# A change to a kernel

A Trainium2 kernel in raw Bass. Each change is traced through the code before it is run; then its result is given, and at the end why.

## The inputs

From the reference program:

~~~python
D_MODEL = 1024
BATCH = 1
SEQ = 512
DEPTH = 2
GRID_W = 64
CTX_LEN = 256
HEAD_DIM = 64
BLOCK = 128
EPS = 1e-6
ROPE_THETA = 10000.0
NEG_INF = -1e30
A_HEADS = 4
A_KV_HEADS = 2
WINDOW = 128
B_HEADS = 4
B_Q_RANK = 192
B_KV_RANK = 128
B_NOPE = 64
B_ROPE = 32
B_V = 64
C_HEADS = 4
C_QK = 32
C_V = 64
D_HEADS = 4
D_KV_HEADS = 2
N_EXPERTS = 16
CAPACITY_FACTOR = 2
D_EXPERT = 1024
A_COLS = A_HEADS * HEAD_DIM + 2 * A_KV_HEADS * HEAD_DIM
B_COLS = B_Q_RANK + B_KV_RANK + B_ROPE
C_COLS = 4 * C_HEADS * C_QK + C_HEADS * C_V
D_COLS = D_HEADS * HEAD_DIM + 2 * D_KV_HEADS * HEAD_DIM
IN_COLS = A_COLS + B_COLS + C_COLS + D_COLS
COL_SPLITS = (A_COLS, A_COLS + B_COLS, A_COLS + B_COLS + C_COLS)
MIX_WIDTH = A_HEADS * HEAD_DIM + B_HEADS * B_V + C_HEADS * C_V + D_HEADS * HEAD_DIM
kernel_name = "hybrid_parallel_heads_diffusion_block"
_drawn_inputs = setup_inputs
def setup_inputs(seed: int = 0) -> dict:
    key = jax.random.key(seed)
    ks = jax.random.split(key, 24)
    D, L = D_MODEL, DEPTH
    def nrm(i, shape, s):
        return jax.random.normal(ks[i], shape, jnp.float32) * s
    def gain(i, shape):
        return 1.0 + nrm(i, shape, 0.02)
    return {
        "x": nrm(0, (BATCH, SEQ, D), 1.0),
        "c": nrm(1, (BATCH, D), 1.0),
        "ctx": nrm(2, (BATCH, CTX_LEN, D), 1.0),
        "c_ctx": nrm(3, (D,), 1.0),
        "w_mod": nrm(4, (L, D, 6 * D), 0.5 * D ** -0.5),
        "b_mod": nrm(5, (L, 6 * D), 0.02),
        "g_attn": gain(6, (L, D)),
        "g_ffn": gain(7, (L, D)),
        "w_in": nrm(8, (L, D, IN_COLS), D ** -0.5),
        "a_sink": nrm(9, (L, A_HEADS), 0.5),
        "b_q_norm": gain(10, (L, B_Q_RANK)),
        "b_w_uq": nrm(11, (L, B_Q_RANK, B_HEADS * (B_NOPE + B_ROPE)), B_Q_RANK ** -0.5),
        "b_kv_norm": gain(12, (L, B_KV_RANK)),
        "b_w_ukv": nrm(13, (L, B_KV_RANK, B_HEADS * (B_NOPE + B_V)), B_KV_RANK ** -0.5),
        "c_lambda": nrm(14, (L, 4, C_QK), 0.1),
        "c_subln": gain(15, (L, C_V)),
        "d_q_norm": gain(16, (L, HEAD_DIM)),
        "d_k_norm": gain(17, (L, HEAD_DIM)),
        "w_out": nrm(18, (L, MIX_WIDTH, D), MIX_WIDTH ** -0.5),
        "w_router": nrm(19, (L, D, N_EXPERTS), D ** -0.5),
        "w_gate": nrm(20, (L, N_EXPERTS, D, D_EXPERT), D ** -0.5),
        "w_up": nrm(21, (L, N_EXPERTS, D, D_EXPERT), D ** -0.5),
        "w_down": nrm(22, (L, N_EXPERTS, D_EXPERT, D), D_EXPERT ** -0.5),
        "g_final": gain(23, (D,)),
    }
def setup_inputs(seed=0):
    import zlib
    import numpy as np
    out = dict(_drawn_inputs(seed))
    spreads = {}
    factors = {'g_attn': 8.0,
     'g_ffn': 5.832,
     'a_sink': 8.0,
     'b_q_norm': 8.0,
     'b_w_uq': 2.691,
     'b_kv_norm': 8.0,
     'c_lambda': 2.997,
     'c_subln': 8.0,
     'd_q_norm': 8.0,
     'd_k_norm': 8.0,
     'g_final': 2.905}
    for name, (base, spread) in spreads.items():
        noise = np.random.default_rng([zlib.crc32(name.encode()), seed]).standard_normal(out[name].shape)
        drawn = base * np.exp(spread * noise) if base else spread * noise
        out[name] = __import__('jax').numpy.asarray(drawn.astype(out[name].dtype))
    for name, factor in factors.items():
        out[name] = (out[name] * factor).astype(out[name].dtype)
    return out
~~~

## The kernel

This version passes the check below. Parts that the changes do not touch are left out, as marked.

~~~python
import math
from contextlib import ExitStack
import concourse.bass as bass
import numpy as np
from concourse import mybir
f32 = mybir.dt.float32
f32r = mybir.dt.float32r
u32 = mybir.dt.uint32
ALU = mybir.AluOpType
ACT = mybir.ActivationFunctionType
AX = mybir.AxisListType
P = 128
D, L = 1024, 2
KD = D // P
CTX, LAT = 256, 512
TC, TL = CTX // P, LAT // P
TT = TC + TL
NTOK = CTX + LAT
EPS = 1e-6
NEG = -1e30
GRID_W = 64
HD = 64
B_NOPE, B_ROPE, B_QR, B_KVR = 64, 32, 192, 128
B_QK = B_NOPE + B_ROPE
C_QK = 32
IN_COLS = 2144
NE, FE = 16, 1024
CAP_L, CAP_C = 2 * LAT // NE, 2 * CTX // NE
QUAD = 4
NQ = NE // QUAD
SECTIONS = [("B", 512, B_QR, 352), ("A", 0, 256, 512), ("C2", 1376, 0, 256), ("D", 1632, 256, 512),
            ("C1", 864, 256, 512)]
STEPS = [(sec, t) for sec in range(len(SECTIONS)) for t in range(TT)]
NSTEP = len(STEPS)
SLOTS = 20
SCALE = [HD ** -0.5] * 4 + [B_QK ** -0.5] * 4 + [C_QK ** -0.5] * 8 + [HD ** -0.5] * 4
KTILE = [0] * 4 + [1, 2, 3, 4] + [5] * 4 + [6] * 4 + [7] * 4
LAST_SLOT = [0, 1, 2, 3, 4, 5, 6, 7, 9, 11, 13, 15, 16, 17, 18, 19]
TURNS = len(LAST_SLOT)
VCOL = [0] * 4 + [128, 128, 256, 256] + [384, 384, 512, 512] + [640] * 4
LAG = 3
OT_AT, OP_AT, QT_AT = (3,), (5, 8), (12, 14, 16)
def keys_of(t, slot):
    if t < TC:
        return list(range(TC))
    if slot < 4:
        b = t - TC
        return list(range(TC)) + [TC + j for j in range(max(b - 1, 0), min(b + 1, TL - 1) + 1)]
    return list(range(TT))
def runs_of(kt):
    runs = []
    for n, k in enumerate(kt):
        if runs and runs[-1][0] + runs[-1][2] == k * P and n % 4:
            runs[-1][2] += P
        else:
            runs.append([k * P, n * P, P])
    return runs
# ... lines 58 to 76 left out
    last = len(tiles) - 1
    plan.append((None, None, None, [("T", last, 0), ("O", last, 0), ("O", last, 1)], None))
    return plan
def uses_act(sec, t):
    return not (SECTIONS[sec][0] == "C1" and t >= TC)
def uses_dve(sec, t):
    name = SECTIONS[sec][0]
    return name in ("B", "D") or (name in ("A", "C1") and t >= TC)
ACT_DONE = np.cumsum([uses_act(*s) for s in STEPS])
DVE_DONE = np.cumsum([uses_dve(*s) for s in STEPS])
def k_jobs(tau):
    out = []
    if 0 <= tau < NSTEP and SECTIONS[STEPS[tau][0]][0] in ("A", "C1", "D"):
        out.append(tau)
    if 0 <= tau - 2 < TT:
        out.append(tau - 2)
    return out
MOD_CHUNKS = [(l, r, k) for l in range(L) for r in range(3) for k in range(KD)]
MOD_AT = {(1 + 3 * g + i // 4, 2 * (i % 4) + 1): KD + g * KD + i for g in range(3 * L - 1) for i in range(KD)}
MOD_STEP = {n: at for at, n in MOD_AT.items()}
MOD_T_AT = {1 + 3 * g + 2: g + 1 for g in range(3 * L - 1)}
MOD_ADD_AT = {1 + 3 * g + 1: g + 1 for g in range(3 * L - 1)}
MOD_SLOTS = 3
K_ORDER = [j for tau in range(NSTEP + 3) for j in k_jobs(tau)]
def jobs_of_quad(with_ctx):
    tiles = list(range(TT)) if with_ctx else list(range(TC, TT))
    out = [("H", f) for f in range(KD)] + [("G", k) for k in range(KD)]
    return out + [("C", (t, h)) for h in range(2) for t in tiles]
COMBINE_BANKS = (6, 7, 0, 1, 2)
def stage_of(st):
    return (0, 0, 1, 1, 0, 0, 1, 1, 2, 2, 2, 2)[st], (0, 0, 0, 0, 1, 1, 1, 1, 0, 0, 1, 1)[st], st % 2
def jobs_through_values(plan, i):
    n = 3
    for _, _, _, jobs, _ in plan:
        for j in jobs:
            n += 1
            if j == ("T", i, 0):
                return n
def backbone_program(nc, A, out):
    ctx = ExitStack()
    with ctx:
        def sb(name, cols, dt=f32, rows=P):
            return ctx.enter_context(nc.sbuf_tensor(name, [rows, cols], dt))
        def sem(name):
            return ctx.enter_context(nc.semaphore(name))
        def view(tensor, p0, n, col, *dims):
            w = tensor.shape[1]
            return bass.AP(tensor, p0 * w + col, [[w, n], *[list(d) for d in dims]])
        X = sb("X", TT * D)
        ident = sb("ident", P)
        iota = sb("iota", LAT)
        mask = sb("mask", 2 * P)
        modrow = sb("modrow", L * 3 * 512)
# ... lines 130 to 152 left out
        kk = sb("kk", 8)
        LI = sb("LI", 16)
        LG = sb("LG", 16)
        AR = 36864
        arena_at = nc.sbuf_base
        ar = sb("arena", AR)
        assert nc.sbuf_base == arena_at + 4 * AR
        LAMP = 22528
        M_RING = 6144
        FIN, FJ = 4096, 2048
        XN, HT0, WIN, PX = 0, 17664, 23808, 32000
        JUNK, T1, T2, T0 = PX, PX + 1024, PX + 1408, PX + 1792
        T1, T2, T0 = PX + 1024, PX + 1536, PX + 2048
        KN = PX + 2560
        BN = PX + 3328
        KR = PX + 3648
        CQT, CKVT = PX + 3744, PX + 4000
        SQ = PX + 4128
        KT, VV, QN = 0, 6144, 10752
        QNW = 1152
        MS1, MS2 = QN + 640, 5 * NTOK
        QN_AT = {"A": 0, "B": 256, "C1": 640, "D": 896}
        QT, WOUT, PB, OS = 17664, 23808, 32000, 22784
        PT = (32000 + 3072, 32000 + 3840, OS + 256)
        RING, SLOT = 0, 2048
        SW = (384, 256)
        RSTAGES = (2, 3)
        def places(l):
            at, p = RSTAGES[l] * QUAD * SLOT, {}
            for name, cols in (("XST", KD * SW[l]), ("HID", SW[l] // P * D), ("HIDT", KD * SW[l]), ("XG", SW[l] // P * D),
                               ("STL", 2 * LAT + (CTX if l == 0 else 0))):
                p[name] = at
                at += cols
# ... lines 186 to 189 left out
            at = RSTAGES[l] * QUAD * SLOT
            n = NTOK if l == 0 else LAT
            for name, cols in (("XN2", n * KD), ("HT2", n * KD), ("AFF", LAT), ("VAL", 64), ("DUP", 2 * P), ("LGT", NTOK),
                               ("PRB", TT * NE), ("LG4", TT * NE)):
                p[name] = at
# ... lines 195 to 197 left out
            return p
        idx = sb("idx", 64, u32)
        LIU = sb("LIU", 12, u32)
        pwa, pwr = sb("pwa", 8), sb("pwr", 8)
        TMP = 36608
        tmp = ar[:, TMP:TMP + 256]
        psS = [ctx.enter_context(nc.psum_tensor(f"psS{i}", [P, 1024], f32)) for i in range(2)]
        psT = ctx.enter_context(nc.psum_tensor("psT", [P, 1024], f32))
        psO = ctx.enter_context(nc.psum_tensor("psO", [P, 512], f32))
        psM = ctx.enter_context(nc.psum_tensor("psM", [P, 512], f32))
        BANKS = [(psS[0], 0), (psS[0], 512), (psS[1], 0), (psS[1], 512), (psT, 0), (psT, 512), (psO, 0), (psM, 0)]
        def bank(b, p0=0, n=P, col=0, w=512):
            t, c = BANKS[b]
            return t[p0:p0 + n, c + col:c + col + w]
        def bankv(b, p0, n, col, *dims):
            t, c = BANKS[b]
            return view(t, p0, n, c + col, *dims)
        s_const, s_x, s_bm = sem("consts_loaded"), sem("tokens_loaded"), sem("bias_loaded")
        s_bm0 = sem("bias_cleared")
# ... lines 217 to 228 left out
        def sems(l, names):
            return {n: sem(f"{n}_{l}") for n in names.split()}
        Z = [sems(l, "sq xn ht htev htevd gt gtev win0 win1 proj pact pdve dsq bsq bn bt btev bs bsa bsd kn kpe kt "
                     "S nb P Cn mixed T PTa PTd O Og mj me fxn_sq fxn fht fhtev fhtevd wused st jp ja jg jd silu prod y qd xg want gt0") for l in range(L)]
        once = {n: sem(n) for n in "wb wo qz lg lgev lt pe_ex prb at dup dupT ffn_done xready".split()}
        for z in Z:
            z.update(once)
        s_w = [sem(f"ring_slot{i}") for i in range(12)]
        def slot_filled(l, q, st, e):
            n = RSTAGES[l]
            base = 96 + 384 * l if st % n < 2 else 0
            return s_w[st % n * QUAD + e], q * (16 * 12 // n) + (base + 16 * (st // n + 1))
        block = ctx.enter_context(nc.Block())
        PLANS = [attention_plan(list(range(TT))), attention_plan(list(range(TC, TT)))]
        TILES = [list(range(TT)), list(range(TC, TT))]
        NCONST = 7 + 12 * L
        rows = nc.dram_tensor("normed_rows", (NTOK, D), f32).ap()
        FP = [places(l) for l in range(L)]
        stl_r, yh_r, yl_r = (nc.alloc_sbuf_tensor_at(name, [P, cols], f32r, offset=arena_at + 4 * FP[0][at])
                             for name, cols, at in (("selection_r", 2 * LAT + CTX, "STL"), ("output_high", 3 * D, "YH"),
                                                    ("output_low", 3 * D, "YL")))
        gfin = ar[:, XN:XN + D]
        @block.sync
        def _(sp):
            def load(dst, src, s, columns=False):
                sp.dma_start(dst, src, allow_slow_non_contiguous=columns).then_inc(s, 16)
            load(X[:, 0:TC * D].rearrange("p (t d) -> p t d", t=TC), A["ctx"][0].rearrange("(t p) d -> p t d", p=P), s_x)
            load(X[:, TC * D:].rearrange("p (t d) -> p t d", t=TL), A["x"][0].rearrange("(t p) d -> p t d", p=P), s_x)
# ... lines 257 to 333 left out
                        m, hf, kh = stage_of(st)
                        w = A[("w_gate", "w_up", "w_down")[m]][l]
                        sp.wait_ge(z["wused"], q * 12 + (st + 1))
                        for e in range(QUAD):
                            slot = st % RSTAGES[l] * QUAD + e
                            load(ar[:, RING + slot * SLOT:RING + (slot + 1) * SLOT].rearrange("p (k n) -> p k n", k=4),
                                 w[bass.ds(q * QUAD + e, 1), kh * 512:(kh + 1) * 512, hf * 512:(hf + 1) * 512]
                                 .rearrange("e (k p) n -> p (e k) n", p=P), s_w[slot])
            sp.wait_ge(Z[L - 1]["ffn_done"], L)
            F = FP[L - 1]
            load(gfin, A["g_final"].partition_broadcast(P), s_x)
            for t in range(TL):
                sp.wait_ge(s_fin, t + 1)
                load(out[0, t * P:(t + 1) * P, :], ar[:, FIN + t * D:FIN + (t + 1) * D], s_out)
            sp.wait_ge(s_out, 16 * TL)
        PBANKS = (2, 3)
        POWS = [1 + 2 * TT + len(TILES[l]) + 1 for l in range(L)]
        @block.gpsimd
        def _(pool):
# ... lines 353 to 355 left out
            def powers(n):
                nonlocal done
                base = done
                with pool.Fori(0, n) as i:
                    pool.wait_ge(s_pin, i + (base + 1))
                    nc.gpsimd.tensor_tensor(pw[:, 8:16], pw[:, 0:8], pw[:, 16:24], ALU.pow).then_inc(s_pout, 1)
                done += n
            for l in range(L):
# ... lines 364 to 369 left out
                powers(len(TILES[l]) + 1)
                nx, F = SW[l] // P, FP[l]
                pool.wait_ge(s_xd, 16 * (l * TT + len(TILES[l])))
                for q in range(NQ):
# ... lines 374 to 382 left out
        def _(pe):
            def mm(o, lhsT, rhs, start=True, stop=True):
                return nc.tensor.matmul(o, lhsT, rhs, start=start, stop=stop)
            def tr(o, in_, n=P):
                return nc.tensor.transpose(o, in_, ident[0:n, 0:n])
# ... lines 388 to 402 left out
            def mod_transpose(g):
                pe.wait_ge(s_mrow, g + 1)
                for t in range(4):
                    last = tr(bank(2, col=t * P, w=P), modrow[:, g * 512 + t * P:g * 512 + (t + 1) * P])
                last.then_inc(s_mT, 1)
            for n in range(KD):
                mod_mult(n)
            for l in range(L):
                z = Z[l]
                def gates(sec, sent, banks, which=range(4)):
                    for n in which:
                        s, jj = n // 2, n % 2
                        j = 2 * (sec % 2) + jj
                        mm(bank(banks[n]), view(ident, 0, P, 32 * j + s, (0, P)),
                           modrow[:, l * 1536 + sec // 2 * 512:l * 1536 + sec // 2 * 512 + 512]).then_inc(z[sent], 1)
# ... lines 418 to 429 left out
                def job(kind, i, r):
                    nonlocal mj
                    t = tiles[i]
                    first = kind == "Q" and i == 0
                    b = 7 - r if first else 7
                    if not first:
                        pe.wait_ge(z["me"], mj)
                    qn = QN + t * QNW
                    if kind == "Q":
                        blocks = [[("A", 0, P), ("A", P, P), ("C1", 0, P), ("C1", P, P)],
                                  [("B", 96 * h, 96) for h in range(4)], [("D", 0, P), ("D", P, P)]][r]
                        for c, (name, a, w) in enumerate(blocks):
                            a += qn + QN_AT[name]
                            last = tr(bank(b, 0, w, c * P, P), ar[:, a:a + w])
                    elif kind == "T":
                        pe.wait_ge(z["Cn"], i + 1)
                        for c in range(2):
                            a = OS + c * P
                            last = tr(bank(b, col=c * P, w=P), ar[:, a:a + P])
                    else:
                        if i == 0 and r == 0:
                            pe.wait_ge(z["wo"], 80 * (l + 1))
                        pe.wait_ge(z["Og"], 4 * (i + 1))
                        for k in range(KD):
                            a = WOUT + k * D + r * 512
                            last = mm(bank(b), ar[:, qn + k * P:qn + (k + 1) * P], ar[:, a:a + 512], k == 0, k == KD - 1)
                    last.then_inc(z["mj"], 1)
                    mj += 1
                pe.wait_ge(z["htev"], TT)
                pe.wait_ge(z["htevd"], TT)
                NB = PBANKS[l]
                for tau in range(NSTEP + 4):
# ... lines 462 to 504 left out
                                   j == 0, j == 1)
                        mm(bank(7), ar[:, CKVT:CKVT + P], wukv[:, :]).then_inc(z["bs"], 1)
                    if tau == NSTEP:
                        pe.wait_ge(z["pact"], int(ACT_DONE[NSTEP - TT - 1]))
                        pe.wait_ge(z["pdve"], int(DVE_DONE[NSTEP - TT - 1]))
                        pe.wait_ge(z["bsd"], TT)
                        pe.wait_ge(z["bsa"], TT)
                        job("Q", 0, 1)
                        job("Q", 0, 2)
                    for i in k_jobs(tau - 1):
                        n = K_ORDER.index(i)
                        name = SECTIONS[STEPS[i][0]][0]
                        pe.wait_ge(z["kn"], n + 1)
                        if n >= 2:
                            pe.wait_ge(z["kt"], n - 1)
                        kb = KN + n % 2 * 384
                        if name == "B":
                            for h in range(4):
                                last = tr(bank(3 + n % 2, 0, 96, h * P, P), ar[:, kb + h * 96:kb + (h + 1) * 96])
# ... lines 524 to 587 left out
                F = FP[l]
# ... lines 589 to 617 left out
                for t in tl:
                    last = tr(bank(2 + t // 4, col=t % 4 * P, w=P), ar[:, F["LGT"] + t * P:F["LGT"] + (t + 1) * P])
                last.then_inc(z["lt"], 1)
                pe.wait_ge(z["prb"], l + 1)
                for t in tl:
# ... lines 623 to 629 left out
                JL = jobs_of_quad(wc)
                NJ = len(JL)
                W = SW[l]
                NX = W // P
                nact, ndve = KD, NJ - KD
                def read(q, n):
                    if JL[n][0] == "G":
                        pe.wait_ge(z["ja"], q * nact + (n - KD + 1 + KD // 2))
                    else:
                        pe.wait_ge(z["jd"], q * ndve + sum(k != "G" for k, _ in JL[:n + 1]))
# ... lines 640 to 706 left out
                def quad(q, final):
# ... lines 708 to 739 left out
                    for n in range(16, NJ):
                        if (n - 16) % half == 0:
                            pe.wait_ge(z["y"], q * 2 + ((n - 16) // half + 1))
                        small(q, n)
                with pe.Fori(0, NQ - 1) as q:
# ... lines 745 to 749 left out
        def _(act):
            def a_(o, i, f=ACT.Copy, **kw):
                return nc.scalar.activation(o, i, f, **kw)
# ... lines 753 to 757 left out
            for l in range(L):
                z = Z[l]
                if l == 0:
                    act.wait_ge(s_x, 16 * 2)
                    for t in range(TT):
                        if t:
                            act.wait_ge(z["sq"], t)
                        a_(ar[:, JUNK:JUNK + D], X[:, t * D:(t + 1) * D], ACT.Square, accum_out=ss[:, t:t + 1]).then_inc(z["sq"], 1)
                tiles = TILES[l]
                mj = 0
                def job(kind, i, r):
                    nonlocal mj
                    t = tiles[i]
                    mj += 1
                    if kind == "O":
                        return
                    if kind == "Q" and i < 2 and r != 1:
                        act.wait_ge(z["qz"], 2 * l + i + 1)
                    act.wait_ge(z["mj"], mj)
                    b = 7 - r if kind == "Q" and i == 0 else 7
                    qt = QT + i % 2 * SLOTS * P
                    if kind == "T":
                        a = QN + t * QNW + 4 * P
                        last = a_(ar[:, a:a + 256], bank(b, w=256))
                    elif r == 1:
                        last = a_(ar[0:96, qt + 4 * P:qt + 8 * P], bank(b, 0, 96, 0, 512))
                    else:
                        s0 = 0 if r == 0 else 16
                        for j in range(2):
                            last = a_(view(ar, 64 * j, 64, qt + (s0 + j) * P, (2 * P, 2), (1, P)),
                                      bankv(b, 64 * j, 64, 0, (P, 2), (1, P)))
                        if r == 0:
                            for j in range(4):
                                last = a_(view(ar, 32 * j, 32, qt + (8 + j) * P, (4 * P, 2), (1, P)),
                                          bankv(b, 32 * j, 32, 256, (P, 2), (1, P)))
                    last.then_inc(z["me"], 1)
                for t in range(TT):
# ... lines 795 to 804 left out
                for tau in range(NSTEP + 4):
                    if tau < NSTEP and uses_act(*STEPS[tau]):
# ... lines 807 to 812 left out
                        if name == "B":
                            if t:
                                act.wait_ge(z["bsq"], 2 * t if l == 0 else 2 * t - min(t, TC))
                            if not noq:
                                a_(ar[:, JUNK:JUNK + B_QR], bank(b, w=B_QR), ACT.Square, accum_out=ss[:, 6:7]).then_inc(z["bsq"], 1)
                            a_(ar[:, JUNK + 256:JUNK + 384], bank(b, col=B_QR, w=B_KVR), ACT.Square,
                               accum_out=ss[:, 7:8]).then_inc(z["bsq"], 1)
                            act.wait_ge(z["pdve"], t + 1)
                            act.sem_inc(z["pact"], 1)
                        elif name == "A":
                            last = a_(ar[:, v:v + P], bank(b, col=384, w=P))
                            if t < TC:
                                n = K_ORDER.index(tau)
                                act.wait_ge(z["kpe"], n - 1)
                                if not noq:
                                    a_(view(ar, 0, P, QN + t * QNW + QN_AT["A"], (64, 2), (128, 2), (1, 64)),
                                       bankv(b, 0, P, 0, (128, 2), (64, 2), (1, 64)))
                                last = a_(ar[:, KN + n % 2 * 384:KN + n % 2 * 384 + P], bank(b, col=256, w=P))
                            last.then_inc(z["pact"], 1)
# ... lines 832 to 866 left out
                    if 0 <= b < TT:
                        n = K_ORDER.index(b)
                        act.wait_ge(z["bs"], b + 1)
                        if n >= 2:
                            act.wait_ge(z["kpe"], n - 1)
                        a_(view(ar, 0, P, KN + n % 2 * 384, (96, 4), (1, 64)), bankv(7, 0, P, 0, (128, 4), (1, 64)))
                        a_(view(ar, 0, P, VV + b * 768 + 128, (64, 4), (1, 64)), bankv(7, 0, P, 64, (128, 4), (1, 64))).then_inc(z["bsa"], 1)
                    if tau == NSTEP:
                        job("Q", 0, 1)
                        job("Q", 0, 2)
                    for i in k_jobs(tau - 1):
                        n = K_ORDER.index(i)
                        sec, t = STEPS[i]
                        name = SECTIONS[sec][0]
                        kb = 3 + n % 2
                        act.wait_ge(z["kpe"], n + 1)
                        if name == "B":
                            last = a_(view(ar, 0, 96, KT + NTOK + t * P, (NTOK, 4), (1, P)), bankv(kb, 0, 96, 0, (P, 4), (1, P)))
                        elif name == "C1":
                            last = a_(view(ar, 0, P, KT + 5 * NTOK + t * P, (NTOK, 2), (1, P)), bankv(kb, 0, P, 0, (P, 2), (1, P)))
                        else:
                            k0 = KT + (0 if name == "A" else 7) * NTOK + t * P
# ... lines 889 to 891 left out
                def squares(i):
                    act.wait_ge(z["me"], 6 * (i + 1))
                    t = tiles[i]
                    a = QN + t * QNW if i < len(tiles) - 1 else WOUT + 6 * D
                    a_(ar[:, a:a + D], X[:, t * D:(t + 1) * D], ACT.Square, accum_out=ss[:, t:t + 1]).then_inc(z["fxn_sq"], 1)
# ... lines 897 to 928 left out
                F, W = FP[l], SW[l]
# ... lines 930 to 948 left out
                NJ = len(jobs_of_quad(wc))
                R = RSTAGES[l]
                def modulated(x, b):
                    a = F["XST"] + x * W
                    k = l * 32 + 16 + x
                    m = l * 96 + 48 + x
                    if wc:
                        a_(ar[:, a + 256:a + 384], bank(b, col=256, w=P), ACT.Identity, scale=eff[:, k + 8:k + 9],
                           bias=modcol[:, m + 8:m + 9])
                    a_(ar[:, a:a + 256], bank(b, w=256), ACT.Identity, scale=eff[:, k:k + 1],
                       bias=modcol[:, m:m + 1]).then_inc(z["ja"], 1)
                def gated(q, hf):
                    act.wait_ge(z["wused"], q * 12 + (R + 2 + 4 * hf))
                    for i in range(W // P):
                        a = F["HID"] + i * D + hf * 512
                        last = a_(ar[:, a:a + 512], bank(i), ACT.Silu)
                    last.then_inc(z["silu"], 1)
                def rounded(q):
                    for n in range(2 * W // P if wc else 0):
                        a = n % (W // P) * D + n // (W // P) * 512
                        act.wait_ge(yf, q * (2 * W // P) + (n + 1))
                        a_(yh_r[:, a:a + 512], ar[:, F["HID"] + a:F["HID"] + a + 512]).then_inc(yh, 1)
# ... lines 971 to 993 left out
        def _(dve):
            chain = [0]
            powers = [0]
            V = nc.vector
            def link(ins):
                chain[0] += 1
                ins.then_inc(s_dve, 1)
                dve.wait_ge(s_dve, chain[0])
            def rsqrt_begin(sums, n, count):
                link(V.tensor_scalar(pw[:, 0:n], sums, 1.0 / count, EPS, ALU.mult, ALU.add))
                powers[0] += 1
                dve.sem_inc(s_pin, 1)
            def rsqrt_end(n):
                dve.wait_ge(s_pout, powers[0])
                link(V.tensor_tensor(pwa[:, 0:n], pw[:, 0:n], pw[:, 8:8 + n], ALU.mult))
                link(V.scalar_tensor_tensor(pwa[:, 0:n], pwa[:, 0:n], -0.5, pw[:, 8:8 + n], ALU.mult, ALU.mult))
                link(V.scalar_tensor_tensor(pwr[:, 0:n], pwa[:, 0:n], 1.5, pw[:, 8:8 + n], ALU.add, ALU.mult))
            def rsqrt(sums, n, count):
                rsqrt_begin(sums, n, count)
                rsqrt_end(n)
# ... lines 1014 to 1032 left out
            def mod_rows(g):
                dve.wait_ge(s_bm, 16 * 8)
                dve.wait_ge(s_mused, KD * (g + 1))
                V.tensor_tensor(modrow[:, g * 512:(g + 1) * 512], modrow[:, g * 512:(g + 1) * 512], bank(2),
                                ALU.add).then_inc(s_mrow, 1)
            def mod_columns(g):
                l, r = divmod(g, 3)
                dve.wait_ge(s_mT, g + 1)
                for s in range(2):
                    last = V.tensor_copy(view(modcol, 0, P, l * 96 + 2 * r * 16 + s * 8, (16, 2), (4, 2), (1, 4)),
                                         bankv(2, 0, P, s, (64, 2), (32, 2), (P, 4)))
                last.then_inc(s_mcol, 1)
                if r != 1:
                    f = r // 2
                    dve.wait_ge(s_mcol, g + 1)
                    link(V.scalar_tensor_tensor(view(eff, 0, P, l * 32 + f * 16, (8, 2), (1, 8)),
                                                view(modcol, 0, P, l * 96 + (1 + 3 * f) * 16, (8, 2), (1, 8)), 1.0,
                                                view(gcol, 0, P, l * 16 + f * 8, (0, 2), (1, 8)), ALU.add, ALU.mult))
                    if f == 0:
                        dve.sem_inc(s_eff, 1)
            def rot(src, srcw, half, heads, lt):
                c = lt * 48 + (0 if half == 32 else 32)
                w = TL * 48
                V.tensor_tensor(view(ar, 0, P, T1, (2 * half, heads), (half, 2), (1, half)),
                                src(0, (2 * half, heads), (half, 2), (1, half)),
                                view(rope, 0, P, c, (0, heads), (0, 2), (1, half)), ALU.mult)
                V.tensor_tensor(view(ar, 0, P, T2, (2 * half, heads), (1, half)), src(half, (2 * half, heads), (1, half)),
                                view(rope, 0, P, 2 * w + c, (0, heads), (1, half)), ALU.mult)
                link(V.tensor_tensor(view(ar, 0, P, T2 + half, (2 * half, heads), (1, half)), src(0, (2 * half, heads), (1, half)),
                                     view(rope, 0, P, w + c, (0, heads), (1, half)), ALU.mult))
            for l in range(L):
                z = Z[l]
# ... lines 1065 to 1082 left out
                for tau in range(NSTEP + 4):
# ... lines 1084 to 1087 left out
                    if tau < NSTEP and uses_dve(*STEPS[tau]):
                        sec, t = STEPS[tau]
                        name = SECTIONS[sec][0]
                        b, lt = tau % PBANKS[l], t - TC
                        noq = l == L - 1 and t < TC
                        dve.wait_ge(z["proj"], tau + 1)
                        if name == "A":
                            dve.wait_ge(z["pact"], int(ACT_DONE[tau]))
                        def src(col, *dims, b=b):
                            return bankv(b, 0, P, col, *dims)
                        if name == "B":
                            dve.wait_ge(z["bsq"], 2 * (t + 1) if l == 0 else 2 * (t + 1) - min(t + 1, TC))
# ... lines 1100 to 1104 left out
                            rsqrt(ss[:, 8:10], 2, B_KVR)
                            if t:
                                dve.wait_ge(z["bt"], t)
                            if not noq:
                                link(V.tensor_scalar(ar[:, BN:BN + B_QR], bank(b, w=B_QR), pwr[:, 0:1], None, ALU.mult))
                            link(V.tensor_scalar(ar[:, BN + B_QR:BN + 320], bank(b, col=B_QR, w=B_KVR), pwr[:, 1:2], None, ALU.mult))
                            dve.sem_inc(z["bn"], 1)
                            kr = KR + t % 3 * 32
                            if t >= TC:
                                rot(lambda col, *dims: src(320 + col, *dims), 0, 16, 1, lt)
                                link(V.tensor_tensor(ar[:, kr:kr + 32], ar[:, T1:T1 + 32], ar[:, T2:T2 + 32], ALU.add))
                            else:
                                link(V.tensor_copy(ar[:, kr:kr + 32], bank(b, col=320, w=32)))
                            dve.sem_inc(z["pdve"], 1)
                        else:
                            heads, half = (16, 16) if name == "C1" else (6, 32)
                            nk = 256 if name == "C1" else 128
                            n = K_ORDER.index(tau)
                            kb = KN + n % 2 * 384
                            if name == "D":
# ... lines 1125 to 1131 left out
                                rsqrt_begin(ss[:, 10:16], 6, HD)
                                link(V.tensor_tensor(ar[:, T0 + q0:T0 + 384], bank(b, col=q0, w=384 - q0),
                                                     gD[:, l * 384 + q0:l * 384 + 384], ALU.mult))
                                rsqrt_end(6)
                                link(V.tensor_tensor(view(ar, 0, P, T0 + q0, (64, 6 - hq), (1, 64)), view(ar, 0, P, T0 + q0, (64, 6 - hq), (1, 64)),
                                                     view(pwr, 0, P, hq, (1, 6 - hq), (0, 64)), ALU.mult))
                                def src(col, *dims):
                                    return view(ar, 0, P, T0 + col, *dims)
                            if t >= TC:
                                rot(src, 0, half, heads, lt)
                                in0, in1 = (lambda c, *d: view(ar, 0, P, T1 + c, *d)), (lambda c, *d: view(ar, 0, P, T2 + c, *d))
                            if n >= 2:
                                dve.wait_ge(z["kpe"], n - 1)
                            qa = QN + t * QNW + QN_AT[name]
                            if name == "C1":
                                qv, iv = (view(ar, 0, P, qa, (1, 256)), (0, (1, 256)))
                            else:
                                qv, iv = (view(ar, 0, P, qa, (64, 2), (128, 2), (1, 64)), (0, (128, 2), (64, 2), (1, 64)))
                            if t >= TC:
                                link(V.tensor_tensor(qv, in0(*iv), in1(*iv), ALU.add))
                                link(V.tensor_tensor(ar[:, kb:kb + nk], in0(256, (1, nk)), in1(256, (1, nk)), ALU.add))
                            else:
                                if not noq:
                                    link(V.tensor_copy(qv, src(*iv)))
                                link(V.tensor_copy(ar[:, kb:kb + nk], src(256, (1, nk))))
                            dve.sem_inc(z["pdve"], 1)
                            if n:
                                dve.wait_ge(z["kn"], n)
                            dve.sem_inc(z["kn"], 1)
                    b = tau - 2
                    if 0 <= b < TT:
                        n = K_ORDER.index(b)
                        noq = l == L - 1 and b < TC
                        dve.wait_ge(z["bs"], b + 1)
                        qa = QN + b * QNW + QN_AT["B"] + 64
                        if not noq:
                            link(V.tensor_copy(view(ar, 0, P, qa - 64, (96, 4), (1, 64)), bankv(6, 0, P, 0, (96, 4), (1, 64))))
                        if b >= TC:
                            rot(lambda col, *dims: bankv(6, 0, P, 64 + col, (96, 4), *dims[1:]), 0, 16, 4, b - TC)
                            link(V.tensor_tensor(view(ar, 0, P, qa, (96, 4), (1, 32)), view(ar, 0, P, T1, (32, 4), (1, 32)),
                                                 view(ar, 0, P, T2, (32, 4), (1, 32)), ALU.add))
                        elif not noq:
                            link(V.tensor_copy(view(ar, 0, P, qa, (96, 4), (1, 32)), bankv(6, 0, P, 64, (96, 4), (1, 32))))
                        if n >= 2:
                            dve.wait_ge(z["kpe"], n - 1)
                        link(V.tensor_copy(view(ar, 0, P, KN + n % 2 * 384 + 64, (96, 4), (1, 32)),
                                           view(ar, 0, P, KR + b % 3 * 32, (0, 4), (1, 32))))
                        dve.sem_inc(z["bsd"], 1)
# ... lines 1180 to 1184 left out
                def job(kind, i, r):
                    nonlocal mj
                    t = tiles[i]
                    mj += 1
                    if kind == "O":
                        dve.wait_ge(z["mj"], mj)
                        g = (0 if t >= TC else 1) * D + r * 512
                        link(V.tensor_tensor(bank(7), bank(7), gtb[:, g:g + 512], ALU.mult))
                        x = t * D + r * 512
                        V.tensor_tensor(X[:, x:x + 512], X[:, x:x + 512], bank(7), ALU.add).then_inc(z["me"], 1)
                mj = 3
                for s, v, pv, jobs, ahead in PLANS[l]:
# ... lines 1197 to 1214 left out
                    if s is not None:
# ... lines 1216 to 1219 left out
                        S = psS[s % 2]
# ... lines 1221 to 1247 left out
                    if pv is not None and pv % 4 == 3:
# ... lines 1249 to 1252 left out
                        if g == 2:
# ... lines 1254 to 1256 left out
                            V.tensor_tensor(view(ar, 0, P, OS, (128, 2), (64, 2), (1, 64)),
                                            bankv(6, 0, P, 0, (256, 2), (192, 2), (1, 64)),
                                            view(rr, 0, P, p0 + 8, (4, 2), (2, 2), (0, 64)), ALU.mult).then_inc(z["Og"], 1)
                        else:
# ... lines 1261 to 1279 left out
                F = FP[l]
                PRB, AFF, VAL, DUP, LGT, LG4 = (F[n] for n in ("PRB", "AFF", "VAL", "DUP", "LGT", "LG4"))
                dve.wait_ge(z["fxn_sq"], len(tl))
                rsqrt(ss[:, t0:TT], len(tl), D)
# ... lines 1284 to 1298 left out
                V.tensor_copy(ar[:, LGT + CTX:LGT + NTOK], bank(0)).then_inc(z["lgev"], 1)
                dve.wait_ge(z["lt"], l + 1)
                nt = len(tl)
                def pv3(a):
                    return view(ar, 0, P, a + t0 * NE, (NE, nt), (1, NE))
                def bc3(c):
                    return view(ar, 0, P, TMP + c, (1, nt), (0, NE))
                V.tensor_reduce(view(ar, 0, P, LG4 + t0 * NE, (NE, TL - t0), (1, NE)), bankv(2, 0, P, t0 * P, (P, TL - t0), (1, NE), (32, 4)),
                                AX.X, ALU.add)
                link(V.tensor_reduce(view(ar, 0, P, LG4 + TL * NE, (NE, TT - TL), (1, NE)), bankv(3, 0, P, 0, (P, TT - TL), (1, NE), (32, 4)),
                                     AX.X, ALU.add))
                lt_ = view(ar, 0, P, LG4 + t0 * NE, (NE, nt), (1, NE))
# ... lines 1311 to 1316 left out
                V.tensor_tensor(pv3(PRB), pv3(PRB), bc3(16), ALU.mult).then_inc(z["prb"], 1)
                link(V.memset(ar[0:48, AFF:AFF + LAT], -1.0))
                link(V.memset(ar[0:48, DUP:DUP + 2 * P], 0.0))
                dve.wait_ge(z["at"], l + 1)
                link(V.tensor_copy(ar[0:NE, AFF:AFF + LAT], bank(0, 0, NE, 0, LAT)))
                if l == 0:
                    link(V.tensor_copy(ar[32:48, AFF:AFF + CTX], bank(1, 0, NE, 0, CTX)))
                for r in range(CAP_L // 8):
                    v8 = ar[0:48, VAL + 8 * r:VAL + 8 * r + 8]
                    link(V.max(v8, ar[0:48, AFF:AFF + LAT]))
                    last = (V.max_index(idx[0:48, 8 * r:8 * r + 8], v8, ar[0:48, AFF:AFF + LAT]))
                    if r < CAP_L // 8 - 1:
                        last = V.match_replace(ar[0:48, AFF:AFF + LAT], v8, ar[0:48, AFF:AFF + LAT], -2.0)
                    link(last)
                for n, dst in enumerate((LI, LG)):
                    o = DUP + n * P
                    srcs = [idx[0:NE, :], idx[32:48, :]] if n == 0 else [ar[0:NE, VAL:VAL + 64], ar[32:48, VAL:VAL + 64]]
                    for j in range(2):
                        last = V.tensor_copy(ar[0:NE, o + 64 * j:o + 64 * j + 64], srcs[0])
                    if l == 0:
# ... lines 1337 to 1340 left out
                    if l == 0:
                        for j in range(4):
                            last = V.tensor_copy(view(dst, 32 * j, 32, 8, (1, 4)), bankv(5 + n, 32 * j, 32, 32 + j, (4, 4)))
                    for j in range(2):
                        last = V.tensor_copy(view(dst, 64 * j, 64, 0, (1, 8)), bankv(5 + n, 64 * j, 64, j, (2, 8)))
                    link(last)
                    if n == 0:
# ... lines 1348 to 1353 left out
                JL = jobs_of_quad(wc)
                NJ = len(JL)
                NX = SW[l] // P
                R = RSTAGES[l]
                ndve = NJ - KD
                STL, HID, HIDT = F["STL"], F["HID"], F["HIDT"]
                def selection(pairs, quads):
                    t, a = (stl_r, 0) if wc else (ar, STL)
                    for pr in range(2):
                        last = V.tensor_scalar(t[:, a + pr * LAT:a + (pr + 1) * LAT], iota[:, :], pairs(pr), None, ALU.is_equal)
                    if wc:
                        last = V.tensor_scalar(t[:, a + 2 * LAT:a + 2 * LAT + CTX], iota[:, 0:CTX], quads, None, ALU.is_equal)
                    last.then_inc(z["st"], 1)
                def quad(q, final, col):
                    def small(n):
                        kind, x = JL[n]
                        b = 6 + n % 2 if n < 16 else COMBINE_BANKS[(n - 16) % len(COMBINE_BANKS)]
                        dve.wait_ge(z["jp"], q * NJ + (n + 1 - (KD if final and n >= 16 else 0)))
                        if kind == "H":
                            ins = V.tensor_copy(ar[:, HIDT + x * SW[l]:HIDT + (x + 1) * SW[l]], bank(b, w=SW[l]))
                        else:
                            t, hf = x
                            a = t * D + hf * 512
                            ins = V.tensor_tensor(X[:, a:a + 512], X[:, a:a + 512], bank(b), ALU.add)
                        ins.then_inc(z["jd"], 1)
                    for hf in range(2):
# ... lines 1380 to 1385 left out
                        for n in range(4):
                            small(4 * hf + n)
                    selection(lambda pr: col(LI, q * 2 + pr), col(LI, q + 8))
                    for hf in range(2):
                        dve.wait_ge(z["wused"], q * 12 + (R + 10 + 2 * hf))
# ... lines 1391 to 1415 left out
                with dve.Fori(0, NQ - 1) as q:
                    quad(q, False, lambda t, c: t[:, bass.ds(c, 1)])
                quad(NQ - 1, True, lambda t, c: t[:, c:c + 1])
                dve.sem_inc(z["xready"], 1)
# ... lines 1420 to 1425 left out
INPUTS = ["x", "c", "ctx", "c_ctx", "w_mod", "b_mod", "g_attn", "g_ffn", "w_in", "a_sink", "b_q_norm", "b_w_uq", "b_kv_norm",
          "b_w_ukv", "c_lambda", "c_subln", "d_q_norm", "d_k_norm", "w_out", "w_router", "w_gate", "w_up", "w_down", "g_final"]
def shape_constants():
    col = np.arange(P)
    before = np.where(col[None, :] >= col[:, None], 0.0, NEG)
    after = np.where(col[None, :] <= col[:, None], 0.0, NEG)
# ... lines 1432 to 1447 left out
def kernel(**inputs):
# ... lines 1449 to 1456 left out
    for name, a in given.items():
        arrays[f"in_{name}"] = a
        aps[name] = nc.dram_tensor(f"in_{name}", a.shape, _mybir.dt.from_np(a.dtype), kind="ExternalInput").ap()
    out = nc.dram_tensor("out_0", (1, LAT, D), _mybir.dt.float32, kind="ExternalOutput").ap()
# ... lines 1461 to 1464 left out
~~~

## The check

Each version is built for the chip and then run in the instruction-level simulator with its race detector on. The run must end, and the outputs must be finite and agree with the reference within bounds. A version can fail by a data race, a semaphore race, a deadlock, NaN or inf, wrong values, a read of memory that it has not written, or a refusal by the build. The simulator fills memory that was never written with NaN and refuses most reads of bytes that still belong to an earlier tile.

## Change 1, to the kernel above

~~~diff
--- before.py
+++ after.py
@@ -511,7 +511,7 @@
                         pe.wait_ge(z["bsa"], TT)
                         job("Q", 0, 1)
                         job("Q", 0, 2)
-                    for i in k_jobs(tau - 1):
+                    for i in k_jobs(tau - 2):
                         n = K_ORDER.index(i)
                         name = SECTIONS[STEPS[i][0]][0]
                         pe.wait_ge(z["kn"], n + 1)
@@ -874,7 +874,7 @@
                     if tau == NSTEP:
                         job("Q", 0, 1)
                         job("Q", 0, 2)
-                    for i in k_jobs(tau - 1):
+                    for i in k_jobs(tau - 2):
                         n = K_ORDER.index(i)
                         sec, t = STEPS[i]
                         name = SECTIONS[sec][0]
~~~

### Trace

1. Hunks.
- Hunk 1, `pe` stream: the key-transpose loop takes `k_jobs(tau - 2)` instead of `k_jobs(tau - 1)`. It touches waits on `kn` and `kt`, reads of `KN + n % 2 * 384`, PSUM bank `3 + n % 2`, and moves against `proj`, `bs` and the two `job("Q", ...)` calls.
- Hunk 2, `act` stream: the same delay for the evacuation loop. It touches the wait on `kpe`, bank `3 + n % 2` and writes to `KT`.

2. Numbers. TT = 6, NSTEP = 30. Steps 0-5 are B, 6-11 A, 12-17 C2, 18-23 D, 24-29 C1. `k_jobs(2..5)` give [0], [1], [2], [3]; `k_jobs(6)` = [6, 4]; `k_jobs(7)` = [7, 5]; `k_jobs(8)` = [8]. So `K_ORDER` = [0, 1, 2, 3, 6, 4, 7, 5, 8, 9, 10, 11, 18..29], 24 jobs.

3. Is a job lost at the end? The loop runs tau = 0..33, so `tau - 2` reaches 31. The last job, 29, comes from `k_jobs(29)` at tau = 31. All 24 are still issued, in the same order, on both engines.

4. New trips. Job n = 0 runs at trip 4, n = 1 at 5, n = 2 at 6, n = 3 at 7, n = 4 and 5 at 8, n = 6 and 7 at 9. Before the change each ran one trip earlier.

5. Who increments `kpe`? That line is left out (524 to 587, also `kt` in 889 to 891). The printed uses fix its meaning: `act.wait_ge(z["kpe"], n + 1)` precedes the read of bank `3 + n % 2` that PE's transposes of job n fill, so the count n + 1 comes from PE's job n. It cannot reach n − 1 before PE does job n − 2.

6. The B refill of `KN` on ScalarE: `act.wait_ge(z["kpe"], n - 1)` with b = tau − 2. Trip 4: b = 2, n = 2, needs `kpe` ≥ 1, job 0, PE trip 4. That job waits `kn` ≥ 1 for b = 0, written at trip 2. Trip 5: n = 3, needs `kpe` ≥ 2, job 1, PE trip 5, whose `kt` wait is skipped as n < 2. Both can be met; the slack of one trip is now used up.

7. Trip 6 on ScalarE: step 6 is A, t = 0 < TC. After the value copy come `n = K_ORDER.index(tau)` = 4 and `act.wait_ge(z["kpe"], n - 1)`, so `kpe` ≥ 3, job n = 2. PE does that job at trip 6 and waits `kn` ≥ 3 (b = 2, trip 4) and `kt` ≥ 1 (ScalarE's evacuation of job 0, trip 4). ScalarE gets past this wait.

8. Still trip 6, the B block: b = 4, n = `K_ORDER.index(4)` = 5. `act.wait_ge(z["bs"], 5)`, then `act.wait_ge(z["kpe"], 4)`: PE must finish job n = 3. Can it? PE now does job 3 at trip 7, behind `pe.wait_ge(z["kt"], n - 1)` = `kt` ≥ 2 and after job 2 (needs 1). ScalarE's evacuation of job 1 lies at trip 5, so `kt` = 2 is reached. `kn` ≥ 4 belongs to b = 3, trip 5. The job's own waits are met.

9. What precedes job 3 in PE's trip 7? The printed `mm(bank(7), ..., wukv[:, :]).then_inc(z["bs"], 1)` stands above the key loop. Both readers wait `bs` ≥ b + 1 at b = tau − 2. Bank 7 is single, so the matmul for b = 5 has to follow ScalarE's `bsa` = 5 and VectorE's `bsd` = 5, which both come after `kpe` ≥ 4. The trip of that matmul and its waits are in lines 462 to 504, left out. If it is issued at trip 7 or earlier, PE waits for `bsa`/`bsd` = 5 ahead of job 3 and the cycle closes here.

10. Trip 7, should step 9 resolve. ScalarE, step 7, A, t = 1: n = 6, `kpe` ≥ 5, job 4, now PE trip 8. Job 4 waits `kt` ≥ 3, ScalarE trip 6, met. But `pact` for step 7 is incremented only after this wait. PE trip 8 projects step 8 into bank 8 % 2 = 0 for l = 0, released by step 6, so this may pass.

11. Trip 7, B block: b = 5, n = 7, `act.wait_ge(z["kpe"], 6)`, job n = 5. PE's job 5 waits `pe.wait_ge(z["kt"], 4)`: four evacuations, the fourth being job 3. ScalarE now evacuates job 3 in the key loop of trip 7, which stands below the B block in the same stream. ScalarE waits for PE's job 5, and PE waits for an evacuation that ScalarE has not yet issued. Originally job 3 was evacuated at trip 6, ahead of this wait. The cycle rests on printed waits and holds on every schedule.

12. Remaining places. Jobs 28 and 29 move to trips 30 and 31, after the `job("Q", 0, ...)` calls on banks 6 and 5, disjoint from 3 and 4. They are never reached. No operand, shape or space changes, so the build has nothing new to refuse. All `KN` and bank reuse keeps its counted waits, so no new race precedes the stall.

13. Weighing. The cycle of step 9 (trip 6) is likely but depends on unseen lines; that of step 11 (trip 7, layer 0) is certain. Both are hangs. The forecast is a deadlock in the first layer's projection loop, with ScalarE stuck on `kpe` and PE on `bsa`/`bsd` or `kt`.

Verdict before the run: it deadlocks (chance of passing: 2 in 100).

### Result

The version deadlocked.

~~~text
DeadlockException: Deadlock detected!
simulate(): machine quiescent with 13 timeline(s) still parked — deadlock:
  Core 0: PE waits for ACT, ACT waits for PE.
  The program has branches, so an instruction said to be still to come may never run.
  Core 0: PE is stuck at I-1091 (EventSemaphore, just before kernel.py:385): bsa_0 (Sem139) is 4 and must be >= 5. ACT I-7631 (Activation, kernel.py:752) would add 1, but comes 1 instruction after I-7630, where ACT is stuck; 1 more instruction would add to it.
  Core 0: ACT is stuck at I-7630 (Activation, kernel.py:752): kpe_0 (Sem142) is 3 and must be >= 4. PE I-1100 (Matmult, kernel.py:387) would add 1, but comes 8 instructions after 
~~~

## Trying a fix

Steps 8 and 9 hold. PE at I-1091 needs `bsa_0` ≥ 5 (is 4) before job n = 3. ACT at I-7630, the refill for b = 4, n = 5, needs `kpe_0` ≥ 4 (is 3). The message is cut after "8 instructions after". Hunk 1 puts job 3 behind the matmul, so that line goes back. Step 11's cycle needs ACT's refill below its evacuation.

~~~diff
--- before.py
+++ after.py
@@ -512,5 +512,5 @@
                         job("Q", 0, 1)
                         job("Q", 0, 2)
-                    for i in k_jobs(tau - 2):
+                    for i in k_jobs(tau - 1):
                         n = K_ORDER.index(i)
                         name = SECTIONS[STEPS[i][0]][0]
@@ -865,15 +865,17 @@
                            scale=bgcol[:, l * 3 + 2:l * 3 + 3]).then_inc(z["btev"], 1)
                     b = tau - 2
-                    if 0 <= b < TT:
-                        n = K_ORDER.index(b)
-                        act.wait_ge(z["bs"], b + 1)
-                        if n >= 2:
-                            act.wait_ge(z["kpe"], n - 1)
-                        a_(view(ar, 0, P, KN + n % 2 * 384, (96, 4), (1, 64)), bankv(7, 0, P, 0, (128, 4), (1, 64)))
-                        a_(view(ar, 0, P, VV + b * 768 + 128, (64, 4), (1, 64)), bankv(7, 0, P, 64, (128, 4), (1, 64))).then_inc(z["bsa"], 1)
                     if tau == NSTEP:
                         job("Q", 0, 1)
                         job("Q", 0, 2)
-                    for i in k_jobs(tau - 2):
+                    for i in k_jobs(tau - 2) + [None]:
+                        if i is None:
+                            if 0 <= b < TT:
+                                n = K_ORDER.index(b)
+                                act.wait_ge(z["bs"], b + 1)
+                                if n >= 2:
+                                    act.wait_ge(z["kpe"], n - 1)
+                                a_(view(ar, 0, P, KN + n % 2 * 384, (96, 4), (1, 64)), bankv(7, 0, P, 0, (128, 4), (1, 64)))
+                                a_(view(ar, 0, P, VV + b * 768 + 128, (64, 4), (1, 64)), bankv(7, 0, P, 64, (128, 4), (1, 64))).then_inc(z["bsa"], 1)
+                            continue
                         n = K_ORDER.index(i)
                         sec, t = STEPS[i]
~~~

PE issues job 3 at trip 6, needing `kt` ≥ 2 from ACT's trip 5, so `kpe` reaches 4. At trip 7 ACT evacuates job 3 before the refill with n = 7, so PE's job 5 gets `kt` ≥ 4. ACT keeps its one-trip delay, and counts and addresses stay. The risk is a left-out wait: lines 832 to 866 or the loop's tail could rely on the old order, or change `b`. A pass is likely. Chance of passing: 85 in 100.

The patched version passed the check.

The run confirms that the patched order ends and computes correct values in the simulator; the patched version was not run on a chip. It cures the fault but gives up half of the change: TensorE's loop is back at `k_jobs(tau - 1)`, and only ScalarE's evacuation stays a trip later. The moved B block was not tested alone, so its need rests on the printed waits of step 11. Nothing from the left-out lines broke it.

## Why change 1 failed

The rule comes from the code: each engine runs its stream in order, so an increment placed behind a wait that depends on it never fires. Before the change, TensorE issued job 3 in trip 6, ahead of its wait for the fifth `bsa`, and ScalarE evacuated that job in the same trip. A chip would hang as well (not run): the Trainium skill, "Debugging Trainium Hangs", names unsatisfiable semaphore waits as a cause of hangs.

The trace in hindsight. Steps 8 and 9 decided it. Step 9 rested on left-out lines for TensorE's bank 7 wait, and the message settles that it precedes job 3. Step 5 inferred the `kpe` increment, which the message places on a TensorE Matmult. Step 9 also gives bank 7 as the reason for `bsd`; in the printed B block VectorE reads bank 6, and ScalarE alone reads bank 7, which `bsa` guards. The second cycle, step 11, was never reached in the failing run and rests on the left-out `kt` increment, so "certain" in step 13 is too strong. By the printed waits, restoring TensorE's line alone would leave it. The patched version avoids it, since ScalarE evacuates job 3 in trip 7 above the B block, but no run tested the first hunk without the second.

To carry over. When a stage of a hand-pipelined loop is moved to another trip, recompute for each counted wait the trip in which its increment is now issued, and check that it does not fall behind a wait that needs, directly or through other waits, a later increment of the waiting engine. Check the order inside a trip too. Do this first at trips where two jobs share one double buffer, as with `k_jobs(6)` = [6, 4].
